# PSUM pool split, finer interleaving of matrix products, and an early start of the first output projection

A Trainium2 kernel in Tile, reviewed for correctness before it was run.

## The reference

~~~python
import math
import jax, jax.numpy as jnp
from jax import lax
import numpy as np
D_MODEL = 1024
BATCH = 1
SEQ = 512
DEPTH = 2
HEAD_DIM = 64
H_A = 8
KV_RANK = 128
H_IDX = 8
D_IDX = 64
TOPK_MAX = 256
H_B = 8
Q_BLOCK = 128
N_BUCKETS = 32
T5_MAX_DIST = 128
G_C = 8
CHUNK = 128
C_WIDTH = G_C * HEAD_DIM
G_D = 8
D_WIDTH = G_D * HEAD_DIM
CONV_W = 3
D_FF = 2816
N_EVEN = (DEPTH + 1) // 2
N_ODD = DEPTH // 2
ALPHA = (2.0 * DEPTH) ** 0.25
BETA = (8.0 * DEPTH) ** -0.25
LN_EPS = 1e-5
EVEN_WIDTHS = (H_A * HEAD_DIM, KV_RANK, H_IDX * D_IDX, D_IDX, H_IDX,
               H_B * HEAD_DIM, H_B * HEAD_DIM, H_B * HEAD_DIM, H_B)
ODD_WIDTHS = (C_WIDTH, C_WIDTH, D_WIDTH, D_WIDTH, D_WIDTH)
EVEN_PROJ = sum(EVEN_WIDTHS)
ODD_PROJ = sum(ODD_WIDTHS)
EVEN_MIX = H_A * HEAD_DIM + H_B * HEAD_DIM
ODD_MIX = C_WIDTH + D_WIDTH
kernel_name = "hybrid_dsa_fox_gmlp_shortconv_trunk"
def _split(h, widths):
    out, off = [], 0
    for w in widths:
        out.append(h[..., off:off + w])
        off += w
    return out
def layer_norm(x, g, b=None):
    xf = x.astype(jnp.float32)
    mu = jnp.mean(xf, axis=-1, keepdims=True)
    xc = xf - mu
    var = jnp.mean(xc * xc, axis=-1, keepdims=True)
    y = xc * lax.rsqrt(var + LN_EPS) * g.astype(jnp.float32)
    if b is not None:
        y = y + b.astype(jnp.float32)
    return y.astype(x.dtype)
def causal_dwconv(z, w):
    width, ch = w.shape
    return lax.conv_general_dilated(
        z, w[:, None, :].astype(z.dtype), window_strides=(1,),
        padding=[(width - 1, 0)], dimension_numbers=('NWC', 'WIO', 'NWC'),
        feature_group_count=ch)
def t5_bucket(dist):
    max_exact = N_BUCKETS // 2
    n = jnp.maximum(dist, 0)
    nf = jnp.maximum(n, 1).astype(jnp.float32)
    large = max_exact + (jnp.log(nf / max_exact) / math.log(T5_MAX_DIST / max_exact)
                         * (N_BUCKETS - max_exact)).astype(jnp.int32)
    large = jnp.minimum(large, N_BUCKETS - 1)
    return jnp.where(n < max_exact, n, large)
def to_blocks(a):
    return jnp.moveaxis(a.reshape(a.shape[0], -1, Q_BLOCK, *a.shape[2:]), 1, 0)
def from_blocks(a):
    a = jnp.moveaxis(a, 0, 1)
    return a.reshape(a.shape[0], -1, *a.shape[3:])
def even_mixer(x, w_in, w_uk, w_uv, b_f, w_o, rel_bias):
    bsz, seq, _ = x.shape
    k_sel = min(TOPK_MAX, seq // 4)
    n_blk = seq // Q_BLOCK
    h = x @ w_in
    q_a, c_kv, q_idx, k_idx, w_idx, q_b, k_b, v_b, f_in = _split(h, EVEN_WIDTHS)
    q_a = q_a.reshape(bsz, seq, H_A, HEAD_DIM)
    q_lat = jnp.einsum('bshd,hrd->bshr', q_a, w_uk) * (HEAD_DIM ** -0.5)
    q_idx = q_idx.reshape(bsz, seq, H_IDX, D_IDX) * (D_IDX ** -0.5)
    w_idx = w_idx * (H_IDX ** -0.5)
    q_b = q_b.reshape(bsz, seq, H_B, HEAD_DIM) * (HEAD_DIM ** -0.5)
    k_b = k_b.reshape(bsz, seq, H_B, HEAD_DIM)
    v_b = v_b.reshape(bsz, seq, H_B, HEAD_DIM)
    log_f = jax.nn.log_sigmoid(f_in.astype(jnp.float32) + b_f.astype(jnp.float32))
    cum_f = jnp.cumsum(log_f, axis=1)
    cum_f_keys = jnp.swapaxes(cum_f, 1, 2)
    key_pos = jnp.arange(seq)
    bidx = jnp.arange(bsz)[:, None, None]
    def block(args):
        i, ql, qi, wi, qb, fq = args
        q_pos = i * Q_BLOCK + jnp.arange(Q_BLOCK)
        causal = key_pos[None, :] <= q_pos[:, None]
        idx = jnp.einsum('bthd,bsd->bths', qi, k_idx)
        score = jnp.einsum('bth,bths->bts', wi, jax.nn.relu(idx)).astype(jnp.float32)
        score = jnp.where(causal[None], score, -jnp.inf)
        _, sel = lax.top_k(score, k_sel)
        valid = sel <= q_pos[None, :, None]
        c_sel = c_kv[bidx, sel]
        la = jnp.einsum('bthr,btkr->bhtk', ql, c_sel).astype(jnp.float32)
        bias = rel_bias[t5_bucket(q_pos[None, :, None] - sel)]
        la = la + jnp.moveaxis(bias, -1, 1).astype(jnp.float32)
        la = jnp.where(valid[:, None], la, -jnp.inf)
        pa = jax.nn.softmax(la, axis=-1).astype(c_sel.dtype)
        oa = jnp.einsum('bhtk,btkr->bthr', pa, c_sel)
        lb = jnp.einsum('bthd,bshd->bhts', qb, k_b).astype(jnp.float32)
        lb = lb + jnp.swapaxes(fq, 1, 2)[..., None] - cum_f_keys[:, :, None, :]
        lb = jnp.where(causal[None, None], lb, -jnp.inf)
        pb = jax.nn.softmax(lb, axis=-1).astype(v_b.dtype)
        ob = jnp.einsum('bhts,bshd->bthd', pb, v_b)
        return oa, ob
    oa, ob = lax.map(block, (jnp.arange(n_blk), to_blocks(q_lat), to_blocks(q_idx),
                             to_blocks(w_idx), to_blocks(q_b), to_blocks(cum_f)))
    o_a = jnp.einsum('bshr,hrd->bshd', from_blocks(oa), w_uv).reshape(bsz, seq, H_A * HEAD_DIM)
    o_b = from_blocks(ob).reshape(bsz, seq, H_B * HEAD_DIM)
    return jnp.concatenate([o_a, o_b], axis=-1) @ w_o
def odd_mixer(x, w_in, sgu_g, sgu_w, sgu_b, conv_w, w_o):
    bsz, seq, _ = x.shape
    h = x @ w_in
    u, v, g_b, g_c, z = _split(h, ODD_WIDTHS)
    u = jax.nn.gelu(u)
    v = layer_norm(jax.nn.gelu(v).reshape(bsz, seq, G_C, HEAD_DIM), sgu_g)
    v = v.reshape(bsz, seq // CHUNK, CHUNK, G_C, HEAD_DIM)
    mix = jnp.einsum('gts,bnsgd->bntgd', jnp.tril(sgu_w), v) + jnp.swapaxes(sgu_b, 0, 1)[:, :, None]
    o_c = u * mix.reshape(bsz, seq, C_WIDTH)
    o_d = g_b * causal_dwconv(g_c * z, conv_w)
    return jnp.concatenate([o_c, o_d], axis=-1) @ w_o
def conv_ffn(x, w_up, conv_w, w_down):
    h = causal_dwconv(x @ w_up, conv_w)
    g, v = jnp.split(h, 2, axis=-1)
    return (jax.nn.silu(g) * v) @ w_down
def setup_inputs(seed: int = 0) -> dict:
    key = jax.random.key(seed)
    ks = jax.random.split(key, 18)
    def nrm(k, shape, scale):
        return jax.random.normal(k, shape, jnp.float32) * scale
    return {
        "x": nrm(ks[0], (BATCH, SEQ, D_MODEL), 1.0),
        "ln_g": 1.0 + nrm(ks[1], (DEPTH, 2, D_MODEL), 0.02),
        "ln_b": nrm(ks[2], (DEPTH, 2, D_MODEL), 0.02),
        "rel_bias": nrm(ks[3], (N_BUCKETS, H_A), 0.5),
        "ev_w_in": nrm(ks[4], (N_EVEN, D_MODEL, EVEN_PROJ), D_MODEL ** -0.5),
        "ev_w_uk": nrm(ks[5], (N_EVEN, H_A, KV_RANK, HEAD_DIM), KV_RANK ** -0.5),
        "ev_w_uv": nrm(ks[6], (N_EVEN, H_A, KV_RANK, HEAD_DIM), KV_RANK ** -0.5),
        "ev_b_f": jax.random.uniform(ks[7], (N_EVEN, H_B), jnp.float32, 1.0, 4.0),
        "ev_w_o": nrm(ks[8], (N_EVEN, EVEN_MIX, D_MODEL), BETA * EVEN_MIX ** -0.5),
        "od_w_in": nrm(ks[9], (N_ODD, D_MODEL, ODD_PROJ), D_MODEL ** -0.5),
        "od_sgu_g": 1.0 + nrm(ks[10], (N_ODD, G_C, HEAD_DIM), 0.02),
        "od_sgu_w": nrm(ks[11], (N_ODD, G_C, CHUNK, CHUNK), CHUNK ** -0.5),
        "od_sgu_b": 1.0 + nrm(ks[12], (N_ODD, G_C, CHUNK), 0.1),
        "od_conv_w": nrm(ks[13], (N_ODD, CONV_W, D_WIDTH), CONV_W ** -0.5),
        "od_w_o": nrm(ks[14], (N_ODD, ODD_MIX, D_MODEL), BETA * ODD_MIX ** -0.5),
        "ffn_w_up": nrm(ks[15], (DEPTH, D_MODEL, 2 * D_FF), D_MODEL ** -0.5),
        "ffn_conv_w": nrm(ks[16], (DEPTH, CONV_W, 2 * D_FF), CONV_W ** -0.5),
        "ffn_w_down": nrm(ks[17], (DEPTH, D_FF, D_MODEL), BETA * D_FF ** -0.5),
    }
def reference(x, ln_g, ln_b, rel_bias, ev_w_in, ev_w_uk, ev_w_uv, ev_b_f, ev_w_o,
              od_w_in, od_sgu_g, od_sgu_w, od_sgu_b, od_conv_w, od_w_o,
              ffn_w_up, ffn_conv_w, ffn_w_down):
    for layer in range(DEPTH):
        j = layer // 2
        if layer % 2 == 0:
            m = even_mixer(x, ev_w_in[j], ev_w_uk[j], ev_w_uv[j], ev_b_f[j], ev_w_o[j], rel_bias)
        else:
            m = odd_mixer(x, od_w_in[j], od_sgu_g[j], od_sgu_w[j], od_sgu_b[j], od_conv_w[j], od_w_o[j])
        x = layer_norm(ALPHA * x + m, ln_g[layer, 0], ln_b[layer, 0])
        f = conv_ffn(x, ffn_w_up[layer], ffn_conv_w[layer], ffn_w_down[layer])
        x = layer_norm(ALPHA * x + f, ln_g[layer, 1], ln_b[layer, 1])
    return x
_drawn_inputs = setup_inputs
def setup_inputs(seed=0):
    import zlib
    import numpy as np
    out = dict(_drawn_inputs(seed))
    spreads = {}
    factors = {'rel_bias': 3.304, 'od_sgu_g': 8.0, 'od_sgu_b': 3.646}
    for name, (base, spread) in spreads.items():
        noise = np.random.default_rng([zlib.crc32(name.encode()), seed]).standard_normal(out[name].shape)
        drawn = base * np.exp(spread * noise) if base else spread * noise
        out[name] = __import__('jax').numpy.asarray(drawn.astype(out[name].dtype))
    for name, factor in factors.items():
        out[name] = (out[name] * factor).astype(out[name].dtype)
    return out
~~~

## The kernel before

This version passed the check below.

~~~python
import math
from contextlib import ExitStack
import numpy as np
import concourse.bass as bass
import concourse.tile as tile
from concourse import mybir
F32 = mybir.dt.float32
FR = mybir.dt.float32r
AF = mybir.ActivationFunctionType
ALU = mybir.AluOpType
PSUM = bass.MemoryType.PSUM
AFTER = mybir.DependencyInfo(mybir.DependencyClass.NoSync, mybir.DependencyReason.DATA)
S = 512
D = 1024
NCH = 4
HD = 64
NH = 8
TOPK = 128
FF = 2816
NFF = FF // 128
ALPHA = float(4.0 ** 0.25)
EPS = 1e-5
BIG = 1e30
TAIL = 4
SEQ = "L2BT2SDV2"
POOL_CUT = range(10, 23)
S1, S2, S3, S4 = 4, 3, 1, 2
WARM = 7
def _f(ap):
    return ap.bitcast(F32)
dve = [None]
class Stream:
    def __init__(self, nc, src, raw, parts, ahead):
        self.nc, self.src, self.raw, self.parts = nc, src, raw, parts
        self.n = src.shape[0]
        self.ahead = ahead
        self.got = {}
        self.pending = {}
        self.loaded = 0
        self.split_to = 0
        self.hooks = {}
        self.big = {}
        self.on_pool = ()
    def load_to(self, n):
        while self.loaded < min(n, self.n):
            t = self.raw.tile([128, 1024], F32, name="raw")
            self.nc.sync.dma_start(t, self.src[self.loaded])
            self.pending[self.loaded] = t
            self.loaded += 1
    def _split(self, i):
        nc = self.nc
        self.load_to(i + 1)
        t = self.pending.pop(i)
        if i in self.hooks:
            self.hooks.pop(i)(t)
        if i in self.big:
            q = self.big.pop(i)()
            hi, lo = (q[:, 2 * j:2 * j + 2].rearrange("p a b -> p (a b)") for j in range(2))
        else:
            hi = self.parts.tile([128, 1024], FR, name="whi")
            lo = self.parts.tile([128, 1024], FR, name="wlo")
        nc.scalar.copy(hi, t)
        if i in self.on_pool:
            nc.gpsimd.tensor_tensor(out=lo, in0=t, in1=_f(hi), op=ALU.subtract)
        else:
            dve[0] = nc.vector.tensor_tensor(out=lo, in0=t, in1=_f(hi), op=ALU.subtract)
        self.got[i] = (hi, lo)
    def ready(self, n):
        while self.split_to < min(n, self.n):
            self._split(self.split_to)
            self.split_to += 1
    def get(self, i):
        while self.split_to < min(i + 1 + self.ahead, self.n):
            self._split(self.split_to)
            self.split_to += 1
        return self.got.pop(i)
def _body(ctx, tc, A):
    nc = tc.nc
    E = ctx.enter_context
    cst = E(tc.tile_pool(name="cst", bufs=1))
    quads = E(tc.tile_pool(name="quads", bufs=13))
    rawp = E(tc.tile_pool(name="rawp", bufs=3))
    wp = E(tc.tile_pool(name="wp", bufs=3))
    tmp = E(tc.tile_pool(name="tmp", bufs=8))
    sm = E(tc.tile_pool(name="sm", bufs=4))
    dr = E(tc.tile_pool(name="dr", bufs=1, space=bass.MemoryType.DRAM))
    psum = ExitStack()
    ps = [psum.enter_context(tc.tile_pool(name="ps", bufs=8, space=PSUM))]
    def bank():
        return ps[0].tile([128, 512], F32, name="bank")
    def temp():
        return tmp.tile([128, 512], F32, name="temp")
    def quad(dt=FR):
        return quads.tile([128, 4, 512], dt, name="quad")
    ws = Stream(nc, A["ws"], rawp, wp, 2)
    ws.on_pool = POOL_CUT
    base = [0]
    def unit():
        i = base[0]
        base[0] += 1
        return ws.get(i)
    FIRST = 2
    misc = quad()
    xq = [[quad(), quad()], [quad(), quad()]]
    nc.vector.memset(_f(misc[:, 0]), 0.0)
    w0 = [(rawp.tile([128, 1024], F32, name="raw"), wp.tile([128, 1024], FR, name="whi"),
           wp.tile([128, 1024], FR, name="wlo")) for _ in range(FIRST)]
    def load_w(u, hf):
        c = slice(hf * 512, hf * 512 + 512)
        raw, hi, lo = (t[:, c] for t in w0[u])
        nc.sync.dma_start(raw, A["ws"][u][:, c])
        nc.scalar.copy(hi, raw)
        nc.vector.tensor_tensor(out=lo, in0=raw, in1=_f(hi), op=ALU.subtract)
    def load_x(k):
        r = temp()
        nc.sync.dma_start(r, A["xT"][:, k])
        hi, lo = xq[0][k // 4][:, k % 4], xq[1][k // 4][:, k % 4]
        nc.scalar.copy(hi, r)
        nc.vector.tensor_tensor(out=lo, in0=r, in1=_f(hi), op=ALU.subtract)
    load_w(0, 0)
    load_x(0)
    load_w(1, 0)
    for k in (1, 2, 3):
        load_x(k)
    load_w(0, 1)
    load_x(4)
    load_w(1, 1)
    for k in (5, 6, 7):
        load_x(k)
    ws.loaded = ws.split_to = base[0] = FIRST
    ident = cst.tile([128, 128], F32)
    nc.gpsimd.memset(ident, 1.0)
    nc.gpsimd.affine_select(out=ident, in_=ident, pattern=[[-1, 128]], compare_op=ALU.is_equal,
                            fill=0.0, base=0, channel_multiplier=1)
    mhalf = cst.tile([128, 1], F32)
    nc.vector.memset(mhalf, -0.5)
    mhalf8 = cst.tile([128, 8], F32)
    nc.vector.memset(mhalf8, -0.5)
    bf = cst.tile([128, 1], F32)
    nc.gpsimd.dma_start(bf[64:72], A["b_f"])
    def mm3(out, a, b, first, last):
        nc.tensor.matmul(out, a[0], b[0], start=first, stop=False)
        nc.tensor.matmul(out, a[0], b[1], start=False, stop=False)
        return nc.tensor.matmul(out, a[1], b[0], start=False, stop=last)
    def xk(xt, k, a=0, b=S):
        return xt[0][k // 4][:, k % 4, a:b], xt[1][k // 4][:, k % 4, a:b]
    def wk(w, a, b):
        return w[0][:, a:b], w[1][:, a:b]
    def half(w, xt, p, a, b):
        for k in range(8):
            m = mm3(p[:, a:b], wk(w, k * 128, k * 128 + 128), xk(xt, k, a, b), k == 0, k == 7)
        return m
    def proj(w, xt):
        p = bank()
        half(w, xt, p, 0, S)
        return p
    def proj_steps(w, xt, p):
        for k in range(8):
            mm3(p, wk(w, k * 128, k * 128 + 128), xk(xt, k), k == 0, k == 7)
            yield
    last_mm = [None]
    def proj_t(us, xt, n):
        p = bank()
        for k in range(8):
            o = (k % 2) * 512
            last_mm[0] = mm3(p, xk(xt, k, n * 128, n * 128 + 128), wk(us[k // 2], o, o + 512), k == 0, k == 7)
        return p
    def cut2(hi, lo, p, scale=1.0):
        if scale == 1.0:
            nc.scalar.copy(hi, p)
            dve[0] = nc.vector.tensor_tensor(out=lo, in0=p, in1=_f(hi), op=ALU.subtract)
        else:
            nc.scalar.mul(hi, p, scale)
            dve[0] = nc.vector.scalar_tensor_tensor(out=lo, in0=p, scalar=scale, in1=_f(hi),
                                           op0=ALU.mult, op1=ALU.subtract)
    def load_gb(l, i):
        q = quad(F32)
        for s, src in enumerate((A["ln_g"], A["ln_b"])):
            nc.gpsimd.dma_start(q[:, 2 * s:2 * s + 2].rearrange("p a b -> p (a b)"),
                                src[l, i].partition_broadcast(128))
        return [q[:, j] for j in range(4)]
    def load_res(src, n):
        r = []
        for hf in range(2):
            t = temp()
            nc.gpsimd.dma_start(t, src[n * 128:n * 128 + 128, hf * 512:hf * 512 + 512])
            r.append(t)
        return r
    def ln_chunk(n, ph, res, gb, dst):
        st = sm.tile([128, 2, 6], F32, name="st")
        mv = sm.tile([128, 2], F32, name="mv")
        ve = sm.tile([128, 1], F32, name="ve")
        rs = sm.tile([128, 1], F32, name="rs")
        for hf in range(2):
            nc.vector.scalar_tensor_tensor(out=res[hf], in0=res[hf], scalar=ALPHA, in1=ph[hf],
                                           op0=ALU.mult, op1=ALU.add)
            nc.vector.bn_stats(st[:, hf], res[hf])
        nc.vector.bn_aggr(mv, st)
        nc.vector.tensor_scalar(ve, mv[:, 1:2], EPS, None, op0=ALU.add)
        nc.gpsimd.tensor_tensor(out=rs, in0=ve, in1=mhalf, op=ALU.pow)
        for hf in range(2):
            r = res[hf]
            nc.vector.scalar_tensor_tensor(out=r, in0=r, scalar=mv[:, 0:1], in1=gb[hf],
                                           op0=ALU.subtract, op1=ALU.mult)
            if n < NCH - 1:
                nc.scalar.mul(r, r, rs)
                nc.gpsimd.tensor_tensor(out=r, in0=r, in1=gb[2 + hf], op=ALU.add)
            else:
                nc.vector.scalar_tensor_tensor(out=r, in0=r, scalar=rs, in1=gb[2 + hf],
                                               op0=ALU.mult, op1=ALU.add)
            nc.sync.dma_start(dst[n * 128:n * 128 + 128, hf * 512:hf * 512 + 512], r)
    def ln_turn(n, res, xt, after):
        for hf in range(2):
            r = res[hf]
            p = bank()
            for j in range(4):
                t = nc.tensor.transpose(p[:, j * 128:j * 128 + 128], r[:, j * 128:j * 128 + 128], ident)
                if j == 0 and after is not None:
                    tc.add_manual_dep(t.ins, after.ins.name, AFTER, reason="behind the products that hide the norm")
            c = slice(n * 128, n * 128 + 128)
            cut2(xt[0][hf][:, :, c], xt[1][hf][:, :, c], p.rearrange("p (a b) -> p a b", a=4))
    def out_ln(lhs, nk, res_src, l, i, dst, nbig, last=False):
        pb = [[None, None] for _ in range(NCH)]
        for hf in range(2):
            for n in range(NCH):
                pb[n][hf] = bank()
        head = nk - TAIL
        for k in range(head, nk + (0 if last else nbig)):
            ws.big[base[0] + k] = quad
        for k in range(head):
            w = unit()
            for hf in range(2):
                for n in range(NCH):
                    mm3(pb[n][hf], lhs(k, n), wk(w, hf * 512, hf * 512 + 512), k == 0, False)
        us = [unit() for _ in range(TAIL)]
        gb = load_gb(l, i)
        xt = None if last else [[quad(), quad()], [quad(), quad()]]
        rs = []
        for n in range(NCH):
            rs.append(load_res(res_src, n))
            for hf in range(2):
                for k in range(head, nk):
                    m = mm3(pb[n][hf], lhs(k, n), wk(us[k - head], hf * 512, hf * 512 + 512),
                            k == 0, k == nk - 1)
                if not last and hf == 0 and n >= 2:
                    ln_turn(n - 2, rs[n - 2], xt, m)
            ln_chunk(n, pb[n], rs[n], gb, dst)
            if not last:
                ws.ready(base[0] + n + 1)
        late = None if last else [lambda m, n=n: ln_turn(n, rs[n], xt, m) for n in (2, 3)]
        return xt, late
    def ffn(l, xt, late, res_src, dst, last):
        cw = fcw[l]
        with tc.tile_pool(name=f"ffx{l}", bufs=2) as fx:
            hq = []
            def conv(p, j):
                t = temp()
                nc.scalar.mul(t, p, cw[:, j, 2:3])
                nc.vector.scalar_tensor_tensor(out=t[:, 1:], in0=p[:, :S - 1], scalar=cw[:, j, 1:2], in1=t[:, 1:],
                                               op0=ALU.mult, op1=ALU.add)
                nc.vector.scalar_tensor_tensor(out=t[:, 2:], in0=p[:, :S - 2], scalar=cw[:, j, 0:1], in1=t[:, 2:],
                                               op0=ALU.mult, op1=ALU.add)
                return t
            for i in range(NFF):
                if i % 2 == 0:
                    hq.append(quad() if len(hq) < 9 else fx.tile([128, 4, 512], FR, name="quadx"))
                q = hq[-1]
                if i < 2:
                    if i == 0:
                        first = []
                        for j in range(4):
                            w = unit()
                            p = bank()
                            m = half(w, xt, p, 0, 256)
                            first.append((w, p))
                            if j % 2 == 1:
                                late[j // 2](m)
                        for w, p in first:
                            half(w, xt, p, 256, 512)
                    pg, pv = first[2 * i][1], first[2 * i + 1][1]
                else:
                    pg = proj(unit(), xt)
                    pv = proj(unit(), xt)
                tg = conv(pg, i)
                nc.scalar.activation(tg, tg, AF.Silu)
                tv = conv(pv, NFF + i)
                nc.vector.tensor_tensor(out=tv, in0=tg, in1=tv, op=ALU.mult)
                hi, lo = q[:, i % 2], q[:, 2 + i % 2]
                nc.scalar.copy(hi, tv)
                nc.vector.tensor_tensor(out=lo, in0=tv, in1=_f(hi), op=ALU.subtract)
            def lhs(k, n):
                c = slice(n * 128, n * 128 + 128)
                return hq[k // 2][:, k % 2, c], hq[k // 2][:, 2 + k % 2, c]
            return out_ln(lhs, NFF, res_src, l, 1, dst, 4, last)
    x1 = dr.tile([S, D], F32, name="x1")
    x2 = dr.tile([S, D], F32, name="x2")
    x3 = dr.tile([S, D], F32, name="x3")
    with ExitStack() as m0:
        M = m0.enter_context
        mc = M(tc.tile_pool(name="mc", bufs=1))
        dp = M(tc.tile_pool(name="dp", bufs=3))
        ptp = M(tc.tile_pool(name="ptp", bufs=2))
        OFF = [0, 128, 384, 768]
        q = bank()
        for _ in range(WARM):
            nc.tensor.matmul(q, misc[:, 0, :128], misc[:, 0], start=True, stop=True)
        p0 = [bank() for _ in range(FIRST)]
        for k in range(8):
            for u in range(FIRST):
                a = 128 if u else 0
                w = w0[u][1:]
                mm3(p0[u][:, a:], wk(w, k * 128, k * 128 + 128), xk(xq, k, a), k == 0, k == 7)
        p = p0[0]
        cw = temp()
        nc.scalar.copy(cw, p)
        nc.scalar.copy(misc[0:64, 0], p[0:64])
        nc.vector.tensor_tensor(out=misc[0:64, 1], in0=p[0:64], in1=_f(misc[0:64, 0]), op=ALU.subtract)
        nc.scalar.copy(misc[64:128, 0], _f(misc[0:64, 0]))
        nc.vector.tensor_copy(misc[64:128, 1], _f(misc[0:64, 1]))
        z = temp()
        e = temp()
        one = temp()
        g = slice(64, 72)
        nc.scalar.activation(z[g], cw[g], AF.Identity, bias=bf[g])
        nc.vector.scalar_tensor_tensor(out=e[g], in0=z[g], scalar=-1.0, in1=z[g], op0=ALU.mult, op1=ALU.max)
        nc.scalar.activation(e[g], e[g], AF.Exp, scale=-1.0)
        nc.scalar.activation(e[g], e[g], AF.Ln, bias=1.0)
        nc.vector.scalar_tensor_tensor(out=z[g], in0=z[g], scalar=0.0, in1=e[g], op0=ALU.min, op1=ALU.subtract)
        nc.gpsimd.memset(one[g], 1.0)
        nc.vector.tensor_tensor_scan(out=cw[g], data0=one[g], data1=z[g], initial=0.0, op0=ALU.mult, op1=ALU.add)
        fk_d = dr.tile([NH, S], F32, name="fk_d")
        nc.gpsimd.dma_start(fk_d, cw[g])
        for k in range(6, 10):
            ws.big[k] = quad
        qi = [quad(), quad()]
        lt = slice(128, S)
        for m in range(4):
            if m < FIRST - 1:
                p = p0[1 + m]
            else:
                p = bank()
                half(unit(), xq, p, 128, S)
            for s, (a, b) in enumerate(((slice(0, 64), slice(64, 128)), (slice(64, 128), slice(0, 64)))):
                nc.scalar.mul(qi[s][a, m, lt], p[a, lt], float(HD ** -0.5))
                nc.vector.scalar_tensor_tensor(out=qi[s][b, m, lt], in0=p[a, lt], scalar=float(HD ** -0.5),
                                               in1=_f(qi[s][a, m, lt]), op0=ALU.mult, op1=ALU.subtract)
        p = proj(unit(), xq)
        cut2(misc[:, 2], misc[:, 3], p)
        c_hi, c_lo = misc[:, 2], misc[:, 3]
        oh = temp()
        nc.gpsimd.dma_start(oh[:32], A["onehot"])
        rb = mc.tile([32, NH], F32)
        nc.gpsimd.dma_start(rb, A["rel_bias"])
        p = bank()
        nc.tensor.matmul(p[:NH, :384], rb, oh[:32, :384], start=True, stop=True)
        t = temp()
        nc.scalar.mul(t[:NH, :384], p[:NH, :384], -1.0)
        tb_d = dr.tile([NH, 384], F32, name="tb_d")
        nc.gpsimd.dma_start(tb_d, t[:NH, :384])
        p = bank()
        nc.tensor.matmul(p[:, :NH], oh[:32, 384:512], rb, start=True, stop=True)
        far = mc.tile([128, NH], F32)
        nc.scalar.mul(far, p[:, :NH], -1.0)
        tp_d = dr.tile([NH, 128, 384], F32, name="tp_d")
        nc.gpsimd.dma_start(tp_d, tb_d[:, None, :].to_broadcast([NH, 128, 384]))
        T5 = mc.tile([128, NH, 256], F32)
        nc.gpsimd.dma_start(T5, bass.AP(tensor=tp_d.tensor, offset=tp_d.offset + 127,
                                      ap=[[383, 128], [128 * 384, NH], [1, 256]]))
        nc.gpsimd.affine_select(out=T5[:, :, 128:], in_=T5[:, :, 128:], pattern=[[0, NH], [-1, 128]],
                                compare_op=ALU.is_ge, fill=BIG, base=0, channel_multiplier=1)
        p = bank()
        for n in range(NCH):
            nc.tensor.transpose(p[:, n * 128:n * 128 + 128], cw[:, n * 128:n * 128 + 128], ident)
        p3 = p.rearrange("p (a b) -> p a b", a=4)
        nfq = mc.tile([128, NCH, NH], F32)
        nc.scalar.mul(nfq, p3[:, :, 64:72], -1.0)
        wi = mc.tile([128, NCH, NH], F32)
        nc.scalar.mul(wi, p3[:, :, 96:104], float(NH ** -0.5))
        sel = [None] + [mc.tile([128, 128 * (j + 1)], F32, name=f"sel{j}") for j in (1, 2, 3)]
        def scores(j):
            n = 128 * (j + 1)
            for h in range(NH):
                c = slice(j * 128, j * 128 + 128)
                p = bank()
                for s in range(2):
                    nc.tensor.matmul(p[:, :n], qi[h % 2][:, h // 2, c], misc[:, s, :n], start=s == 0, stop=s == 1)
                t = temp()
                nc.scalar.activation(t[:, :n], p[:, :n], AF.Relu)
                s = wi[:, j, h:h + 1]
                if h == 0:
                    nc.vector.tensor_scalar(sel[j], t[:, :n], s, None, op0=ALU.mult)
                else:
                    nc.vector.scalar_tensor_tensor(out=sel[j], in0=t[:, :n], scalar=s, in1=sel[j],
                                                   op0=ALU.mult, op1=ALU.add)
            nc.gpsimd.affine_select(out=sel[j][:, n - 128:], in_=sel[j][:, n - 128:], pattern=[[-1, 128]],
                                    compare_op=ALU.is_ge, fill=-3e38, base=0, channel_multiplier=1)
        def choose():
            for j in (1, 2, 3):
                n = 128 * (j + 1)
                wk2 = temp()
                src = sel[j]
                for r in range(TOPK // 8):
                    m8 = sm.tile([128, 8], F32, name="m8")
                    m = nc.vector.max(out=m8, in_=src)
                    tc.add_manual_dep(m.ins, dve[0].ins.name, AFTER, reason="rounds keep pace with the products")
                    nc.vector.match_replace(out=wk2[:, :n], in_to_replace=m8, in_values=src, imm_value=-3.4e38)
                    src = wk2[:, :n]
                    yield
                nc.vector.tensor_tensor(out=sel[j], in0=wk2[:, :n], in1=sel[j], op=ALU.is_equal)
                nc.gpsimd.tensor_scalar(sel[j], sel[j], BIG, 0.0, op0=ALU.mult, op1=ALU.add)
        for j in (1, 2, 3):
            scores(j)
        bg = choose()
        def step(n=1):
            for _ in range(n):
                next(bg, None)
        us = [unit() for _ in range(4)]
        vB = [quad(), quad()]
        for n in range(NCH):
            p = proj_t(us, xq, n)
            cut2(vB[0][:, n], vB[1][:, n], p)
            step(S1)
        made = {}
        finished = set()
        def pair_b(i):
            q = made[i] = quad()
            if i >= 1:
                ws.big[base[0] + 3] = quad
            for s, scale in ((0, -float(HD ** -0.5)), (2, 1.0)):
                w = unit()
                p = bank()
                for _ in proj_steps(w, xq, p):
                    yield
                cut2(q[:, s], q[:, s + 1], p, scale)
                if i < 2:
                    step(S2)
            finished.add(i)
        ukv = []
        vA = []
        def pair_a(i):
            if i == 0:
                step(100)
            if i == 0:
                ukv.append(unit())
                vA.extend([quad(), quad()])
                for n in range(NCH):
                    p = bank()
                    c = slice(n * 128, n * 128 + 128)
                    mm3(p, (c_hi[:, c], c_lo[:, c]), wk(ukv[0], 512, 1024), True, True)
                    cut2(vA[0][:, n], vA[1][:, n], p)
                    yield
            q = made[4 + i] = quad()
            p = bank()
            mm3(p, wk(ukv[0], i * 128, i * 128 + 128), (c_hi, c_lo), True, True)
            cut2(q[:, 2], q[:, 3], p)
            yield
            w = unit()
            p = bank()
            yield from proj_steps(w, xq, p)
            cut2(q[:, 0], q[:, 1], p, -float(HD ** -0.5))
            finished.add(4 + i)
        fks = []
        def load_fk(h):
            if h < NH:
                fks.append(temp())
                nc.sync.dma_start(fks[-1], fk_d[h].partition_broadcast(128))
        load_fk(0)
        load_fk(1)
        def bias_b(h):
            d = dp.tile([128, 1280], F32, name="d")
            fk = fks.pop(0)
            for j in range(NCH):
                n = 128 * (j + 1)
                o = OFF[j]
                nc.gpsimd.tensor_scalar(d[:, o:o + n], fk[:, :n], 1.0, nfq[:, j, h:h + 1],
                                        op0=ALU.mult, op1=ALU.add)
                nc.gpsimd.affine_select(out=d[:, o + n - 128:o + n], in_=d[:, o + n - 128:o + n],
                                        pattern=[[-1, 128]], compare_op=ALU.is_ge, fill=BIG, base=0,
                                        channel_multiplier=1)
            load_fk(h + 2)
            return d
        def bias_a(h):
            d = dp.tile([128, 1280], F32, name="d")
            nc.gpsimd.tensor_copy(d[:, :128], T5[:, h, 128:])
            for j in (1, 2, 3):
                n = 128 * (j + 1)
                o = OFF[j]
                nc.gpsimd.tensor_tensor(out=d[:, o + n - 256:o + n], in0=sel[j][:, n - 256:], in1=T5[:, h],
                                        op=ALU.add)
                if j > 1:
                    nc.gpsimd.tensor_scalar(d[:, o:o + n - 256], sel[j][:, :n - 256], 1.0, far[:, h:h + 1],
                                            op0=ALU.mult, op1=ALU.add)
            return d
        oq = []
        def dslice(d, j):
            return d[:, OFF[j]:OFF[j] + 128 * (j + 1)]
        st_ = {}
        biases = {}
        def bias(h):
            if h < 16:
                biases[h] = (bias_b if h < 8 else bias_a)(h % 8)
        def logits(h):
            q = made[h // 2]
            d = biases.pop(h)
            r = slice(64 * (h % 2), 64 * (h % 2) + 64)
            b01, b2, b3 = bank(), bank(), bank()
            lg = [b01[:, :128], b01[:, 128:384], b2[:, :384], b3]
            for j in range(NCH):
                n = 128 * (j + 1)
                c = slice(j * 128, j * 128 + 128)
                mm3(lg[j], (q[r, 0, c], q[r, 1, c]), (q[r, 2, :n], q[r, 3, :n]), True, True)
            st_[h] = (d, lg)
        rd_d = dr.tile([8, 2 * NCH, 128], F32, name="rd_d")
        rds = {}
        def soft(h):
            d, lg = st_[h]
            mn = sm.tile([128, 4], F32, name="mn")
            den = sm.tile([128, 4], F32, name="den")
            for j in range(NCH):
                dj = dslice(d, j)
                dve[0] = nc.vector.tensor_tensor_reduce(out=dj, in0=lg[j], in1=dj, scale=1.0, scalar=3e38,
                                               op0=ALU.add, op1=ALU.min, accum_out=mn[:, j:j + 1])
                nc.scalar.activation(dj, dj, AF.Exp, bias=mn[:, j:j + 1], scale=-1.0, accum_out=den[:, j:j + 1])
            st_[h] = (d, den)
        def soft2(h):
            d, den = st_[h]
            if h % 2 == 0:
                rds[h // 2] = sm.tile([128, 8], F32, name="rd")
            o = 4 * (h % 2)
            nc.vector.reciprocal(rds[h // 2][:, o:o + 4], den)
        PO = [0, 512, 896, 1152]
        def turn(h):
            d = st_[h][0]
            p = tri.tile([128, 1536], F32, name="tri")
            for i in range(NCH):
                for j in range(i, NCH):
                    o = PO[i] + (j - i) * 128
                    nc.tensor.transpose(p[:, o:o + 128], d[:, OFF[j] + i * 128:OFF[j] + i * 128 + 128], ident)
            if h % 2 == 1:
                nc.tensor.transpose(p[:8, 1280:1408], rds.pop(h // 2), ident)
                row = temp()[:8, :128]
                nc.scalar.copy(row, p[:8, 1280:1408])
                nc.scalar.dma_start(rd_d[h // 2], row)
            pt = ptp.tile([128, 2, 1280], FR, name="pt")
            cut2(pt[:, 0], pt[:, 1], p[:, :1280])
            st_[h] = pt
        oq = []
        ot = {}
        def values(h):
            pt = st_.pop(h)
            if h % 4 == 0:
                oq.append(quad())
            i = h // 2
            v = vB if h < 8 else vA
            b0 = 64 * (h % 2)
            r = slice(b0, b0 + 64)
            p = bank()
            m = b0 + 64
            hv = h % 8
            if h % 2 == 0:
                ot[i] = [temp()]
            t = ot[i][0]
            for k in range(NCH):
                f = slice(64 * hv - b0, 64 * hv + 64)
                c = slice(PO[k], PO[k] + 512 - 128 * k)
                mm3(p[:m, k * 128:], (v[0][:, k, f], v[1][:, k, f]), (pt[:, 0, c], pt[:, 1, c]), k == 0, k == NCH - 1)
            nc.scalar.copy(t[r], p[r])
            if h % 2 == 1:
                rb = temp()
                for e in range(2):
                    nc.sync.dma_start(rb[64 * e:64 * e + 64], rd_d[i, 4 * e:4 * e + 4].rearrange(
                        "a b -> (a b)").partition_broadcast(64))
                ot[i].append(rb)
        def divide(i):
            t, rb = ot.pop(i)
            q = oq[i // 2]
            o = (q[:, i % 2], q[:, 2 + i % 2])
            eng = nc.gpsimd if i < 4 else nc.vector
            eng.tensor_tensor(out=t, in0=t, in1=rb, op=ALU.mult)
            nc.scalar.copy(o[0], t)
            eng.tensor_tensor(out=o[1], in0=t, in1=_f(o[0]), op=ALU.subtract)
        def work():
            for i in range(2, 4):
                yield from pair_b(i)
            for i in range(4):
                yield from pair_a(i)
        for i in range(2):
            for _ in pair_b(i):
                pass
        todo = work()
        def fill(n):
            for _ in range(n):
                next(todo, None)
        psum.close()
        ps[0] = psum.enter_context(tc.tile_pool(name="psh", bufs=5, space=PSUM))
        tri = psum.enter_context(tc.tile_pool(name="tri", bufs=1, space=PSUM))
        bias(0)
        for h in range(20):
            for c in SEQ:
                if c == "L" and h < 16:
                    while h // 2 not in finished and next(todo, "end") != "end":
                        pass
                    logits(h)
                elif c == "B":
                    bias(h + 1)
                elif c == "D" and h >= 4 and h % 2 == 0:
                    divide(h // 2 - 2)
                elif c == "S" and h < 16:
                    soft(h)
                    step(S3)
                    soft2(h)
                    step(S4)
                elif c == "T" and 1 <= h <= 16:
                    turn(h - 1)
                elif c == "V" and 2 <= h <= 17:
                    values(h - 2)
                elif c.isdigit():
                    fill(int(c))
        psum.close()
        ps[0] = psum.enter_context(tc.tile_pool(name="psm", bufs=8, space=PSUM))
        def lhs(k, n):
            c = slice(n * 128, n * 128 + 128)
            return oq[k // 2][:, k % 2, c], oq[k // 2][:, 2 + k % 2, c]
        fcw = [None, None]
        for l in range(2):
            fcw[l] = cst.tile([128, 2 * NFF, 3], F32, name=f"fcw{l}")
            nc.gpsimd.dma_start(fcw[l], A["fcw"][l])
        xt, late = out_ln(lhs, 8, A["x"], 0, 0, x1, 2)
    xt, late = ffn(0, xt, late, x1, x2, False)
    with ExitStack() as m1:
        M = m1.enter_context
        mc = M(tc.tile_pool(name="mc1", bufs=1))
        vp = M(tc.tile_pool(name="vp", bufs=2))
        sg = mc.tile([128, 512], F32)
        nc.gpsimd.dma_start(sg, A["sgu_g"].partition_broadcast(128))
        sb = mc.tile([128, NH], F32)
        nc.gpsimd.dma_start(sb, A["sgu_b"])
        ocw = mc.tile([128, 4, 3], F32)
        nc.gpsimd.dma_start(ocw, A["ocw"])
        def mask_w(t):
            nc.gpsimd.affine_select(out=t, in_=t, pattern=[[0, 8], [1, 128]], compare_op=ALU.is_ge,
                                    fill=0.0, base=0, channel_multiplier=-1)
        ws.hooks[base[0] + 8] = mask_w
        us = [unit() for _ in range(4)]
        vq = [quad(), quad()]
        for n in range(NCH):
            p = proj_t(us, xt, n)
            if n < 2:
                late[n](last_mm[0])
            t = vp.tile([128, 8, HD], F32, name="vt")
            nc.scalar.activation(t.rearrange("p a b -> p (a b)"), p, AF.Gelu_apprx_tanh)
            st = sm.tile([128, 8, 6], F32, name="st8")
            mv = sm.tile([128, 8, 2], F32, name="mv8")
            ve = sm.tile([128, 8], F32, name="ve8")
            for gi in range(8):
                nc.vector.bn_stats(st[:, gi], t[:, gi])
                nc.vector.bn_aggr(mv[:, gi], st[:, gi])
            nc.vector.tensor_scalar(ve, mv[:, :, 1], EPS, None, op0=ALU.add)
            nc.gpsimd.tensor_tensor(out=ve, in0=ve, in1=mhalf8, op=ALU.pow)
            for gi in range(8):
                nc.vector.tensor_scalar(t[:, gi], t[:, gi], mv[:, gi, 0:1], ve[:, gi:gi + 1],
                                        op0=ALU.subtract, op1=ALU.mult)
            t = t.rearrange("p a b -> p (a b)")
            nc.vector.tensor_tensor(out=t, in0=t, in1=sg, op=ALU.mult)
            nc.scalar.copy(vq[0][:, n], t)
            nc.vector.tensor_tensor(out=vq[1][:, n], in0=t, in1=_f(vq[0][:, n]), op=ALU.subtract)
        us = [unit() for _ in range(4)]
        uq = quad(F32)
        for n in range(NCH):
            p = proj_t(us, xt, n)
            nc.scalar.activation(uq[:, n], p, AF.Gelu_apprx_tanh)
        w = unit()
        for gp in range(4):
            p = bank()
            for j in range(2):
                gi = 2 * gp + j
                f = slice(gi * HD, gi * HD + HD)
                mm3(p[:, j * 256:j * 256 + 256], wk(w, gi * 128, gi * 128 + 128),
                    (vq[0][:, :, f], vq[1][:, :, f]), True, True)
            for j in range(2):
                gi = 2 * gp + j
                f = slice(gi * HD, gi * HD + HD)
                nc.vector.scalar_tensor_tensor(
                    out=uq[:, :, f], in0=p[:, j * 256:j * 256 + 256].rearrange("p (a b) -> p a b", a=4),
                    scalar=sb[:, gi:gi + 1], in1=uq[:, :, f], op0=ALU.add, op1=ALU.mult)
        oq = [quad() for _ in range(4)]
        for ft in range(4):
            p = bank()
            for n in range(NCH):
                nc.tensor.transpose(p[:, n * 128:n * 128 + 128], uq[:, n, ft * 128:ft * 128 + 128], ident)
            cut2(oq[ft // 2][:, ft % 2], oq[ft // 2][:, 2 + ft % 2], p)
        for i in range(4):
            pz = proj(unit(), xt)
            y = temp()
            nc.scalar.copy(y, pz)
            pc = proj(unit(), xt)
            nc.vector.tensor_tensor(out=y, in0=pc, in1=y, op=ALU.mult)
            t = temp()
            nc.scalar.mul(t, y, ocw[:, i, 2:3])
            for dlt in (1, 2):
                nc.vector.scalar_tensor_tensor(out=t[:, dlt:], in0=y[:, :S - dlt], scalar=ocw[:, i, 2 - dlt:3 - dlt],
                                               in1=t[:, dlt:], op0=ALU.mult, op1=ALU.add)
            pb = proj(unit(), xt)
            nc.vector.tensor_tensor(out=t, in0=pb, in1=t, op=ALU.mult)
            q = oq[2 + i // 2]
            hi, lo = q[:, i % 2], q[:, 2 + i % 2]
            nc.scalar.copy(hi, t)
            nc.vector.tensor_tensor(out=lo, in0=t, in1=_f(hi), op=ALU.subtract)
        def lhs(k, n):
            c = slice(n * 128, n * 128 + 128)
            return oq[k // 2][:, k % 2, c], oq[k // 2][:, 2 + k % 2, c]
        xt, late = out_ln(lhs, 8, x2, 1, 0, x3, 2)
    ffn(1, xt, late, x3, A["out"], True)
    psum.close()
def _fm(w):
    m = w.shape[1] // 128
    return w.reshape(8, 128, m, 128).transpose(2, 1, 0, 3).reshape(m, 128, 1024)
def _tm(w):
    return w.reshape(4, 2, 128, 512).transpose(0, 2, 1, 3).reshape(4, 128, 1024)
def _layout(I):
    f = {}
    ev, od = I["ev_w_in"][0], I["od_w_in"][0]
    o = np.cumsum([0, 512, 128, 512, 64, 8, 512, 512, 512, 8])
    q_a, c_kv, q_i, k_i, w_i, q_b, k_b, v_b, f_i = [ev[:, o[i]:o[i + 1]] for i in range(9)]
    zero = np.zeros((1024, 24), np.float32)
    u, v, g_b, g_c, z = [od[:, 512 * i:512 * i + 512] for i in range(5)]
    q_b, k_b, q_a, z, g_c, g_b = [_fm(t) for t in (q_b, k_b, q_a, z, g_c, g_b)]
    w_uk = I["ev_w_uk"][0].transpose(1, 0, 2).reshape(128, 512)
    w_uv = I["ev_w_uv"][0].transpose(1, 0, 2).reshape(128, 512)
    sgu = I["od_sgu_w"][0].transpose(2, 0, 1).reshape(1, 128, 1024)
    parts = [_fm(np.concatenate([k_i, f_i, zero, w_i, zero], 1)), _fm(q_i), _fm(c_kv), _tm(v_b)]
    for i in range(4):
        parts += [q_b[i:i + 1], k_b[i:i + 1]]
    parts += [np.concatenate([w_uk, w_uv], 1)[None], q_a]
    wo = I["ev_w_o"][0].reshape(8, 128, 1024)
    parts += [wo[4:], wo[:4]]
    def ffn(l):
        up = _fm(I["ffn_w_up"][l])
        n = NFF
        inter = np.stack([up[:n], up[n:]], 1).reshape(2 * n, 128, 1024)
        return [inter, I["ffn_w_down"][l].reshape(n, 128, 1024)]
    parts += ffn(0)
    parts += [_tm(v), _tm(u), sgu]
    for i in range(4):
        parts += [z[i:i + 1], g_c[i:i + 1], g_b[i:i + 1]]
    parts += [I["od_w_o"][0].reshape(8, 128, 1024)]
    parts += ffn(1)
    f["ws"] = np.concatenate(parts, 0)
    x = I["x"][0]
    f["x"] = x
    f["xT"] = x.T.reshape(8, 128, S).transpose(1, 0, 2)
    f["ln_g"], f["ln_b"] = I["ln_g"], I["ln_b"]
    f["rel_bias"] = I["rel_bias"]
    f["b_f"] = I["ev_b_f"][0].reshape(NH, 1)
    f["fcw"] = I["ffn_conv_w"].reshape(2, 3, 2 * NFF, 128).transpose(0, 3, 2, 1)
    f["ocw"] = I["od_conv_w"][0].reshape(3, 4, 128).transpose(2, 1, 0)
    f["sgu_g"] = I["od_sgu_g"][0].reshape(512)
    f["sgu_b"] = I["od_sgu_b"][0].T
    oh = np.zeros((32, 512), np.float32)
    for i in range(384):
        n = max(255 - i, 0)
        b = n if n < 16 else min(31, 16 + int(np.log(np.float32(n) / np.float32(16)) / np.float32(math.log(8.0))
                                              * np.float32(16)))
        oh[b, i] = 1.0
    oh[31, 384:] = 1.0
    f["onehot"] = oh
    return {k: np.ascontiguousarray(v, dtype=np.float32) for k, v in f.items()}
def kernel(**inputs):
    import concourse.bacc as _bacc
    from concourse.bass_utils import run_bass_kernel_spmd as _run
    host = _layout({k: np.asarray(v) for k, v in inputs.items()})
    nc = _bacc.Bacc("TRN2", target_bir_lowering=False, num_devices=1)
    arrays, A = {}, {}
    for k, a in host.items():
        arrays[f"in_{k}_dram"] = a
        A[k] = nc.dram_tensor(f"in_{k}_dram", a.shape, mybir.dt.from_np(a.dtype), kind="ExternalInput").ap()
    A["out"] = nc.dram_tensor("out_0_dram", (S, D), F32, kind="ExternalOutput").ap()
    with tile.TileContext(nc, schedule_with_timeline_sim=True) as tc:
        with ExitStack() as ctx:
            _body(ctx, tc, A)
    r = _run(nc, [arrays], core_ids=[0])
    return np.asarray(r.results[0]["out_0_dram"]).reshape(1, S, D)
~~~

## The change

The change keeps TensorE busier during the sixteen-head attention loop. Projections are issued one matmul at a time and slipped between the transposes of `turn`, and `logits` and `values` alternate two product runs. The first half of the output projection, which needs only the B heads, starts from head 15 on through `begin()`. To let its sums outlive the loop, PSUM becomes a permanent five-bank pool plus three banks that serve first as `tri` and later as ordinary banks; the T5 table is also built after the scores.

~~~diff
--- before.py
+++ after.py
@@ -21,9 +21,9 @@
 ALPHA = float(4.0 ** 0.25)
 EPS = 1e-5
 BIG = 1e30
 TAIL = 4
-SEQ = "L2BT2SDV2"
+SEQ = "L4BT2SDV3"
 POOL_CUT = range(10, 23)
 S1, S2, S3, S4 = 4, 3, 1, 2
 WARM = 7
 def _f(ap):
@@ -83,12 +83,17 @@
     wp = E(tc.tile_pool(name="wp", bufs=3))
     tmp = E(tc.tile_pool(name="tmp", bufs=8))
     sm = E(tc.tile_pool(name="sm", bufs=4))
     dr = E(tc.tile_pool(name="dr", bufs=1, space=bass.MemoryType.DRAM))
-    psum = ExitStack()
-    ps = [psum.enter_context(tc.tile_pool(name="ps", bufs=8, space=PSUM))]
+    ps5 = E(tc.tile_pool(name="ps5", bufs=5, space=PSUM))
+    ps3 = ExitStack()
+    tri = ps3.enter_context(tc.tile_pool(name="tri", bufs=1, space=PSUM))
+    more = []
+    turnus = [0]
     def bank():
-        return ps[0].tile([128, 512], F32, name="bank")
+        turnus[0] += 1
+        pool = more[0] if more and turnus[0] % 8 >= 5 else ps5
+        return pool.tile([128, 512], F32, name="bank")
     def temp():
         return tmp.tile([128, 512], F32, name="temp")
     def quad(dt=FR):
         return quads.tile([128, 4, 512], dt, name="quad")
@@ -141,8 +146,18 @@
     def mm3(out, a, b, first, last):
         nc.tensor.matmul(out, a[0], b[0], start=first, stop=False)
         nc.tensor.matmul(out, a[0], b[1], start=False, stop=False)
         return nc.tensor.matmul(out, a[1], b[0], start=False, stop=last)
+    def mms(out, a, b, first, last):
+        for i, (u, v) in enumerate(((a[0], b[0]), (a[0], b[1]), (a[1], b[0]))):
+            nc.tensor.matmul(out, u, v, start=first and i == 0, stop=last and i == 2)
+            yield
+    def both(*runs):
+        runs = list(runs)
+        while runs:
+            for r in list(runs):
+                if next(r, "end") == "end":
+                    runs.remove(r)
     def xk(xt, k, a=0, b=S):
         return xt[0][k // 4][:, k % 4, a:b], xt[1][k // 4][:, k % 4, a:b]
     def wk(w, a, b):
         return w[0][:, a:b], w[1][:, a:b]
@@ -155,10 +170,9 @@
         half(w, xt, p, 0, S)
         return p
     def proj_steps(w, xt, p):
         for k in range(8):
-            mm3(p, wk(w, k * 128, k * 128 + 128), xk(xt, k), k == 0, k == 7)
-            yield
+            yield from mms(p, wk(w, k * 128, k * 128 + 128), xk(xt, k), k == 0, k == 7)
     last_mm = [None]
     def proj_t(us, xt, n):
         p = bank()
         for k in range(8):
@@ -218,27 +232,32 @@
                 if j == 0 and after is not None:
                     tc.add_manual_dep(t.ins, after.ins.name, AFTER, reason="behind the products that hide the norm")
             c = slice(n * 128, n * 128 + 128)
             cut2(xt[0][hf][:, :, c], xt[1][hf][:, :, c], p.rearrange("p (a b) -> p a b", a=4))
-    def out_ln(lhs, nk, res_src, l, i, dst, nbig, last=False):
-        pb = [[None, None] for _ in range(NCH)]
-        for hf in range(2):
-            for n in range(NCH):
-                pb[n][hf] = bank()
+    def out_ln(lhs, nk, res_src, l, i, dst, nbig, last=False, begun=None):
         head = nk - TAIL
-        for k in range(head, nk + (0 if last else nbig)):
-            ws.big[base[0] + k] = quad
-        for k in range(head):
-            w = unit()
+        if begun is None:
+            pb = [[None, None] for _ in range(NCH)]
             for hf in range(2):
                 for n in range(NCH):
-                    mm3(pb[n][hf], lhs(k, n), wk(w, hf * 512, hf * 512 + 512), k == 0, False)
+                    pb[n][hf] = bank()
+            for k in range(head, nk + (0 if last else nbig)):
+                ws.big[base[0] + k] = quad
+            for k in range(head):
+                w = unit()
+                for hf in range(2):
+                    for n in range(NCH):
+                        mm3(pb[n][hf], lhs(k, n), wk(w, hf * 512, hf * 512 + 512), k == 0, False)
+        else:
+            pb, run = begun
         us = [unit() for _ in range(TAIL)]
         gb = load_gb(l, i)
         xt = None if last else [[quad(), quad()], [quad(), quad()]]
         rs = []
         for n in range(NCH):
             rs.append(load_res(res_src, n))
+            while begun is not None and pb[min(n + 1, NCH - 1)][1] is None and next(run, "end") != "end":
+                pass
             for hf in range(2):
                 for k in range(head, nk):
                     m = mm3(pb[n][hf], lhs(k, n), wk(us[k - head], hf * 512, hf * 512 + 512),
                             k == 0, k == nk - 1)
@@ -346,29 +365,8 @@
                                                in1=_f(qi[s][a, m, lt]), op0=ALU.mult, op1=ALU.subtract)
         p = proj(unit(), xq)
         cut2(misc[:, 2], misc[:, 3], p)
         c_hi, c_lo = misc[:, 2], misc[:, 3]
-        oh = temp()
-        nc.gpsimd.dma_start(oh[:32], A["onehot"])
-        rb = mc.tile([32, NH], F32)
-        nc.gpsimd.dma_start(rb, A["rel_bias"])
-        p = bank()
-        nc.tensor.matmul(p[:NH, :384], rb, oh[:32, :384], start=True, stop=True)
-        t = temp()
-        nc.scalar.mul(t[:NH, :384], p[:NH, :384], -1.0)
-        tb_d = dr.tile([NH, 384], F32, name="tb_d")
-        nc.gpsimd.dma_start(tb_d, t[:NH, :384])
-        p = bank()
-        nc.tensor.matmul(p[:, :NH], oh[:32, 384:512], rb, start=True, stop=True)
-        far = mc.tile([128, NH], F32)
-        nc.scalar.mul(far, p[:, :NH], -1.0)
-        tp_d = dr.tile([NH, 128, 384], F32, name="tp_d")
-        nc.gpsimd.dma_start(tp_d, tb_d[:, None, :].to_broadcast([NH, 128, 384]))
-        T5 = mc.tile([128, NH, 256], F32)
-        nc.gpsimd.dma_start(T5, bass.AP(tensor=tp_d.tensor, offset=tp_d.offset + 127,
-                                      ap=[[383, 128], [128 * 384, NH], [1, 256]]))
-        nc.gpsimd.affine_select(out=T5[:, :, 128:], in_=T5[:, :, 128:], pattern=[[0, NH], [-1, 128]],
-                                compare_op=ALU.is_ge, fill=BIG, base=0, channel_multiplier=1)
         p = bank()
         for n in range(NCH):
             nc.tensor.transpose(p[:, n * 128:n * 128 + 128], cw[:, n * 128:n * 128 + 128], ident)
         p3 = p.rearrange("p (a b) -> p a b", a=4)
@@ -409,8 +407,29 @@
                 nc.vector.tensor_tensor(out=sel[j], in0=wk2[:, :n], in1=sel[j], op=ALU.is_equal)
                 nc.gpsimd.tensor_scalar(sel[j], sel[j], BIG, 0.0, op0=ALU.mult, op1=ALU.add)
         for j in (1, 2, 3):
             scores(j)
+        oh = temp()
+        nc.gpsimd.dma_start(oh[:32], A["onehot"])
+        rb = mc.tile([32, NH], F32)
+        nc.gpsimd.dma_start(rb, A["rel_bias"])
+        p = bank()
+        nc.tensor.matmul(p[:NH, :384], rb, oh[:32, :384], start=True, stop=True)
+        t = temp()
+        nc.scalar.mul(t[:NH, :384], p[:NH, :384], -1.0)
+        tb_d = dr.tile([NH, 384], F32, name="tb_d")
+        nc.gpsimd.dma_start(tb_d, t[:NH, :384])
+        p = bank()
+        nc.tensor.matmul(p[:, :NH], oh[:32, 384:512], rb, start=True, stop=True)
+        far = mc.tile([128, NH], F32)
+        nc.scalar.mul(far, p[:, :NH], -1.0)
+        tp_d = dr.tile([NH, 128, 384], F32, name="tp_d")
+        nc.gpsimd.dma_start(tp_d, tb_d[:, None, :].to_broadcast([NH, 128, 384]))
+        T5 = mc.tile([128, NH, 256], F32)
+        nc.gpsimd.dma_start(T5, bass.AP(tensor=tp_d.tensor, offset=tp_d.offset + 127,
+                                      ap=[[383, 128], [128 * 384, NH], [1, 256]]))
+        nc.gpsimd.affine_select(out=T5[:, :, 128:], in_=T5[:, :, 128:], pattern=[[0, NH], [-1, 128]],
+                                compare_op=ALU.is_ge, fill=BIG, base=0, channel_multiplier=1)
         bg = choose()
         def step(n=1):
             for _ in range(n):
                 next(bg, None)
@@ -504,12 +523,14 @@
             d = biases.pop(h)
             r = slice(64 * (h % 2), 64 * (h % 2) + 64)
             b01, b2, b3 = bank(), bank(), bank()
             lg = [b01[:, :128], b01[:, 128:384], b2[:, :384], b3]
-            for j in range(NCH):
+            def run(j):
                 n = 128 * (j + 1)
                 c = slice(j * 128, j * 128 + 128)
-                mm3(lg[j], (q[r, 0, c], q[r, 1, c]), (q[r, 2, :n], q[r, 3, :n]), True, True)
+                return mms(lg[j], (q[r, 0, c], q[r, 1, c]), (q[r, 2, :n], q[r, 3, :n]), True, True)
+            both(run(0), run(2))
+            both(run(1), run(3))
             st_[h] = (d, lg)
         rd_d = dr.tile([8, 2 * NCH, 128], F32, name="rd_d")
         rds = {}
         def soft(h):
@@ -535,8 +556,9 @@
             for i in range(NCH):
                 for j in range(i, NCH):
                     o = PO[i] + (j - i) * 128
                     nc.tensor.transpose(p[:, o:o + 128], d[:, OFF[j] + i * 128:OFF[j] + i * 128 + 128], ident)
+                    fill(1)
             if h % 2 == 1:
                 nc.tensor.transpose(p[:8, 1280:1408], rds.pop(h // 2), ident)
                 row = temp()[:8, :128]
                 nc.scalar.copy(row, p[:8, 1280:1408])
@@ -559,12 +581,16 @@
             hv = h % 8
             if h % 2 == 0:
                 ot[i] = [temp()]
             t = ot[i][0]
-            for k in range(NCH):
+            def run(k):
                 f = slice(64 * hv - b0, 64 * hv + 64)
                 c = slice(PO[k], PO[k] + 512 - 128 * k)
-                mm3(p[:m, k * 128:], (v[0][:, k, f], v[1][:, k, f]), (pt[:, 0, c], pt[:, 1, c]), k == 0, k == NCH - 1)
+                return mms(p[:m, k * 128:], (v[0][:, k, f], v[1][:, k, f]), (pt[:, 0, c], pt[:, 1, c]),
+                           k == 0, k == 2)
+            both(run(0), run(3))
+            both(run(1))
+            both(run(2))
             nc.scalar.copy(t[r], p[r])
             if h % 2 == 1:
                 rb = temp()
                 for e in range(2):
@@ -583,25 +609,41 @@
             for i in range(2, 4):
                 yield from pair_b(i)
             for i in range(4):
                 yield from pair_a(i)
+        def lhs(k, n):
+            c = slice(n * 128, n * 128 + 128)
+            return oq[k // 2][:, k % 2, c], oq[k // 2][:, 2 + k % 2, c]
+        pb = [[None, None] for _ in range(NCH)]
+        def begin():
+            us = [unit() for _ in range(4)]
+            for n in range(NCH):
+                for hf in range(2):
+                    p = bank()
+                    for k in range(4):
+                        yield from mms(p, lhs(k, n), wk(us[k], hf * 512, hf * 512 + 512), k == 0, False)
+                    pb[n][hf] = p
+        begun = begin()
+        for k in range(26, 33):
+            ws.big[k] = quad
         for i in range(2):
             for _ in pair_b(i):
                 pass
         todo = work()
         def fill(n):
             for _ in range(n):
                 next(todo, None)
-        psum.close()
-        ps[0] = psum.enter_context(tc.tile_pool(name="psh", bufs=5, space=PSUM))
-        tri = psum.enter_context(tc.tile_pool(name="tri", bufs=1, space=PSUM))
         bias(0)
         for h in range(20):
             for c in SEQ:
                 if c == "L" and h < 16:
                     while h // 2 not in finished and next(todo, "end") != "end":
                         pass
                     logits(h)
+                    if h == 15:
+                        for _ in todo:
+                            pass
+                        todo = begun
                 elif c == "B":
                     bias(h + 1)
                 elif c == "D" and h >= 4 and h % 2 == 0:
                     divide(h // 2 - 2)
@@ -615,18 +657,15 @@
                 elif c == "V" and 2 <= h <= 17:
                     values(h - 2)
                 elif c.isdigit():
                     fill(int(c))
-        psum.close()
-        ps[0] = psum.enter_context(tc.tile_pool(name="psm", bufs=8, space=PSUM))
-        def lhs(k, n):
-            c = slice(n * 128, n * 128 + 128)
-            return oq[k // 2][:, k % 2, c], oq[k // 2][:, 2 + k % 2, c]
+        ps3.close()
+        more.append(ps3.enter_context(tc.tile_pool(name="ps3", bufs=3, space=PSUM)))
         fcw = [None, None]
         for l in range(2):
             fcw[l] = cst.tile([128, 2 * NFF, 3], F32, name=f"fcw{l}")
             nc.gpsimd.dma_start(fcw[l], A["fcw"][l])
-        xt, late = out_ln(lhs, 8, A["x"], 0, 0, x1, 2)
+        xt, late = out_ln(lhs, 8, A["x"], 0, 0, x1, 2, begun=(pb, begun))
     xt, late = ffn(0, xt, late, x1, x2, False)
     with ExitStack() as m1:
         M = m1.enter_context
         mc = M(tc.tile_pool(name="mc1", bufs=1))
@@ -710,9 +749,9 @@
             c = slice(n * 128, n * 128 + 128)
             return oq[k // 2][:, k % 2, c], oq[k // 2][:, 2 + k % 2, c]
         xt, late = out_ln(lhs, 8, x2, 1, 0, x3, 2)
     ffn(1, xt, late, x3, A["out"], True)
-    psum.close()
+    ps3.close()
 def _fm(w):
     m = w.shape[1] // 128
     return w.reshape(8, 128, m, 128).transpose(2, 1, 0, 3).reshape(m, 128, 1024)
 def _tm(w):
~~~

## The check

The check is the build for the chip, then a run in the instruction-level simulator with its race detector on. The run must end, and the outputs must be finite and agree with the reference within bounds. The ways it can end:

A. it passes
B. a data race: two accesses to the same memory (SBUF, PSUM or DRAM) that nothing orders, a PSUM bank conflict among them
C. a semaphore race: a wait that different increments can meet, or an increment or clear that is not ordered with a wait and can change what the wait sees
D. deadlock or hang: instructions wait on each other for ever, whether the build finds the cycle, the simulator stops, or the run times out
E. NaN or inf turns up in an output or on the way
F. wrong values: finite, but they differ from the reference by more than the check allows
G. a read of memory that was never written or still holds another tile's data, or an access out of bounds
H. the build refuses the kernel: no space, an operand or instruction that the hardware rules do not allow, or a check of the builder such as low-precision accumulation
I. the chip stops the program with an error

## The review, before the run

**PSUM space.** `ps5` takes five banks and `tri` ([128,1536] fp32) takes three, so eight in all. `ps3.close()` precedes the new three-bank pool, so the total stays at eight. Before the heads, program order never holds more than about four banks.

**PSUM during heads.** `logits` holds 3 banks until `soft`, a projection holds 1, and `values` runs after `soft`. At h=15, `begin` adds `pb[0][0]` and, at its 13th step inside `turn(14)`, `pb[0][1]`. That makes 3+2=5, which fits. `values(14)` meets three open sums and `values(15)` meets four, so the peak is 5.

**The sixth sum.** `begin` gets 19+19+9+9+9=65 steps by h=19, at 12 per bank. Step 61 opens `pb[2][1]` from `ps5` while five sums are live. It must wait for `ln_chunk(0)`, which comes later in the code. The products that close `pb[0]` need only `oq`, units 27–30 and their own banks. `pb[1][1]` is already set, so `out_ln` does not drive `begin` at n=0. The closing products are therefore ready work that may pass the blocked one, and there is no cycle.

`turnus` stands at 128 there, so `pb[3][0]`, `pb[3][1]` and both banks of `ln_turn(0)` also come from `ps5`. They follow the releases by `ln_chunk(0)` and `ln_chunk(1)`; the peak is again 5.

**Later bank rotation.** Residues 5–7 go to the three-bank pool. Eight consecutive sums split 5/3. The turns in the other `out_ln` calls never need more than three live tiles in the small pool.

**Quads, 13 slots.** New pacing is 9 steps at h=0 and 19 per head after that.
- `made[4]` is written at step 101 (h=5), with exactly 13 live.
- `made[6]` is written at step 151, inside `turn(7)` at h=8, with 13 live.
- `divide(2)` then first writes `oq[1]`: misc 1, xq 4, vB 2, made 3, oq 2, vA 2 = 14.

The old pacing wrote `made[6]` only after `logits(9)`. The extra tile waits for `made[4]`, whose last reader is `logits(9)`. That needs three banks, and at most two others are live (a projection and `values(6)`). `values(6)` does not read `oq`. Nothing on that path waits for `divide(2)`, so the slot comes free.

In the first `out_ln`, oq 4 + units 27–32 + gb = 11, and `xt` makes 15. The earlier passing version had the same count; n=3's products release the rest. Unit 26 is finished before `ln_turn(0)`.

**Weights.** Units 23–25 occupy all three `wp` slots and 26 is a quad via `range(26, 33)`. The next `wp` split, 33, comes after `begin` ends at n=2. Four wanted against three around unit 22 is unchanged.

**Accumulation.** The Trainium skill's PSUM page says a starting matmul clears written bits over its whole bank and quadrants.
- `logits`: runs 0 and 2 are in different banks, as are runs 1 and 3. Run 0 ends before run 1 starts in the shared `b01`.
- `values`: run 0's first matmul is the only start and covers all 512 columns before run 3 adds. The last issued product, k=2, carries the stop.
- `begin` starts at k=0 and never stops; the tail continues with start false and stops at k=7. Each sum has its own bank.

**Data and order.** Units 23–26 are `wo[4:]`, matching heads B in `oq[0]` and `oq[1]`, whose divisions end at h=10. Units 27–30 are `wo[:4]`, matching heads A. `choose` finishes at step 97 (h=5), before `bias(8)` at h=7. T5 is still built long before that.

**Names.** `pb` and `lhs` are rebound later in `_body`, but `begin` is exhausted by n=2 of the first `out_ln`. No generator re-enters itself.

**Temps.** The peak is about 6 of 8.

**Numerics.** Only the order of some sums changes; selection scores are untouched.

Least trusted place: the slot over-subscription at `pb[2][1]` and at `oq[1]`, which rely on later work passing a blocked first write.

A 83%, B 2%, C 1%, D 8%, E 1%, F 2%, G 1%, H 2%, I 0%.

Forecast: A

## The result

The version passed the check. It also gave the right result on a Trainium2 chip.

## Why

No earlier try and no run with a part left out is shown. The passing check and the correct chip result fix the outcome. The reasons below come from reading and counting; every slip named is not run.

**The sixth open sum.** `begin` issues 12 matmuls per bank. From head 15 on, the loop gives it 19+19+9+9+9 = 65 steps, so step 61, at h=19, first writes `pb[2][1]`. Five sums then fill `ps5`.

In code order this waiter comes before its release, which is `ln_chunk(0)` inside `out_ln`. The products closing `pb[0]` use banks already held, and other ready work may pass a blocked first write.

`while begun is not None and pb[min(n + 1, NCH - 1)][1] is None` does not fire at n=0. At n=1 it stops once `pb[3][0]` has been opened. `ln_chunk(0)` frees two banks, just enough for `pb[2][1]` and `pb[3][0]`. `pb[3][1]` is opened at n=2, behind `ln_chunk(1)`. Running `begin` to its end before n=0 would have put eight sums on five banks ahead of any closing product in the code.

**Held weights.** `begin` keeps units 23 to 26 until its last bank, and `wp` has three slots per tag. `for k in range(26, 33)` puts unit 26 in a quad. A range starting at 27 would make unit 26 wait for unit 23, whose last reader comes later, in the product for `pb[3][1]`. That sum cannot get a bank until earlier sums close, and those need unit 26, so a cycle would follow.

**The shared unit counter.** `unit()` hands out weights by call order. `for _ in todo:` only makes sure that the projections are drained before `todo = begun`; by the step count they are already, so `begin` receives units 23 to 26, which are `wo[4:]`. They match heads B in `oq[0]` and `oq[1]`, whose last `divide` is in trip h=10.

**Written bits.** The Trainium skill's PSUM page says that a starting matmul clears the bits of the whole bank in the quadrants it writes, but not the data.
- In `logits`, `both(run(0), run(2))` and then `both(run(1), run(3))` never keep two unfinished sums in `b01`. Pairing runs 0 and 1 would let run 1's start clear run 0's bits, and run 0's next product would overwrite its partial sum.
- In `values`, run 0's first matmul starts the group over all 512 columns before run 3 adds. With the two swapped, that start would overwrite run 3's first product.
- In `begin`, only `k == 0` starts, and the tail in `out_ln` begins at `head` = 4, so nothing restarts the sum.

**Quad slots.** There are 13. `divide(2)` at h=8 asks for a fourteenth, `oq[1]`. Its slot comes from `made[4]`, whose last reader `logits(9)` is later in code and needs nothing from `divide(2)`.

Step 176, in trip h=9, first writes `made[7]`. By then `made[4]` is past its last reader, and so is `misc`: its last reader is the key product whose sum this write copies out of PSUM. What is left is `xq` 4, `vB` 2, `made` 3, `oq` 2 and `vA` 2, which is 13 and fits.

**Pool handover.** `ps3.close()` comes after the last `turn`. Afterwards any eight consecutive calls of `bank()` split five and three, which suits the later eight-sum `out_ln` calls.

**Not settled.** The schedule is not shown, so neither the order in which ready work passed the blocked writes nor the spare room in `temp` slots is known. Whether the change is faster is not shown.

## On a chip

A simulator pass alone leaves open whether the chip's written bits follow the interleaved groups in the same way; the Trainium skill's PSUM page says that a mistake there gives wrong numbers and no error. For this version the correct result on a Trainium2 chip closes that question for the run made; nothing shown speaks of repeated runs or of timing.

## The review in hindsight

The forecast was right. The step that decided it was "The closing products are therefore ready work that may pass the blocked one, and there is no cycle." It rested on a step count, 65 steps at 12 per bank, and on the loop condition that does not drive `begin` at n=0.

The written-bits section was also sound: it checked the pairing by bank in `logits` and the order of run 0 before run 3 in `values`.

In the loop, the quad count closed the wait at `oq[1]` and stopped there. The next quad, `made[7]` at step 176, asks for no fourteenth slot, because the key product that it copies is the last reader of `misc`; the review did not write that count down, but it had no wait to find there. "The peak is about 6 of 8" for the temps was given without a list.

## What to carry to other kernels

When generators are used to interleave work, count their steps per loop trip and find the trip in which each new tile is first written; then compare live tiles with slots there. Where the count is over, place the release in code order and check that nothing on the way to it needs the blocked tile or its bank. When matmul groups are interleaved, check per bank and quadrant that no start falls between another group's products, and that a group's starting product is issued before its other products. When weights come from a shared counter, check that the earlier consumer is drained before the next one begins.
